# A change to a kernel

A Trainium2 kernel in Tile for eight cores. Each change is traced through the code before it is run; then its result is given, and at the end why.

## The inputs

From the reference program:

~~~python
D_MODEL = 2048
BATCH = 1
SEQ = 256
DEPTH = 2
CHUNK = 64
MIX_A = D_MODEL
MIX_B = D_MODEL
MIX = MIX_A + MIX_B
H_A = 8
DV_A = MIX_A // H_A
DK_A = DV_A // 2
QK_A = H_A * DK_A
H_B = 8
DB = MIX_B // H_B
CONV_W = 4
LRU_C = 8.0
EPS = 1e-6
SEG_SIZES = [2 * QK_A, MIX_A, MIX_A, MIX_A, H_A, H_A, MIX_B, MIX_B]
SPLIT_AT = [int(s) for s in np.cumsum(SEG_SIZES)[:-1]]
N_IN = int(sum(SEG_SIZES))
kernel_name = "hymba_style_mlstm_rglru_trunk"
_drawn_inputs = setup_float32
def setup_float32(seed: int = 0) -> dict:
    key = jax.random.key(0)
    ks = jax.random.split(key, 20)
    f32 = jnp.float32
    n = lambda k, shp: jax.random.normal(k, shp, f32)
    u_lam = jax.random.uniform(ks[13], (DEPTH, MIX_B), f32, 0.9, 0.999)
    s_lam = u_lam ** (1.0 / LRU_C)
    return {
        "x": n(ks[0], (BATCH, SEQ, D_MODEL)),
        "norm_g": 1.0 + 0.02 * n(ks[1], (DEPTH, D_MODEL)),
        "w_in": n(ks[2], (DEPTH, D_MODEL, N_IN)) * (D_MODEL ** -0.5),
        "i_bias": 0.1 * n(ks[3], (DEPTH, H_A)),
        "f_bias": jnp.linspace(3.0, 6.0, H_A, dtype=f32)[None, :] + 0.1 * n(ks[4], (DEPTH, H_A)),
        "qk_conv": n(ks[5], (DEPTH, CONV_W, 2 * QK_A)) * (CONV_W ** -0.5),
        "head_norm_g": 1.0 + 0.02 * n(ks[6], (DEPTH, MIX_A)),
        "lru_conv_w": n(ks[7], (DEPTH, CONV_W, MIX_B)) * (CONV_W ** -0.5),
        "lru_conv_b": 0.02 * n(ks[8], (DEPTH, MIX_B)),
        "w_a": n(ks[9], (DEPTH, H_B, DB, DB)) * (DB ** -0.5),
        "b_a": 0.02 * n(ks[10], (DEPTH, MIX_B)),
        "w_x": n(ks[11], (DEPTH, H_B, DB, DB)) * (DB ** -0.5),
        "b_x": 0.02 * n(ks[12], (DEPTH, MIX_B)),
        "lam": jnp.log(s_lam) - jnp.log1p(-s_lam),
        "w_out": n(ks[14], (DEPTH, MIX, D_MODEL)) * (MIX ** -0.5),
        "final_g": 1.0 + 0.02 * n(ks[15], (D_MODEL,)),
    }
def setup_float32(seed=0):
    import zlib
    import numpy as np
    out = dict(_drawn_inputs(seed))
    spreads = {}
    factors = {'i_bias': 27.637, 'head_norm_g': 4.782, 'b_a': 64.0, 'b_x': 39.946, 'final_g': 7.561}
    for name, (base, spread) in spreads.items():
        noise = np.random.default_rng([zlib.crc32(name.encode()), seed]).standard_normal(out[name].shape)
        drawn = base * np.exp(spread * noise) if base else spread * noise
        out[name] = __import__('jax').numpy.asarray(drawn.astype(out[name].dtype))
    for name, factor in factors.items():
        out[name] = (out[name] * factor).astype(out[name].dtype)
    return out
def setup_inputs():
    return {k: jnp.asarray(v).astype(jnp.bfloat16) for k, v in setup_float32(0).items()}
~~~

## The kernel

This version passes the check below.

~~~python
from concourse import mybir
import concourse.bass as bass
AF = mybir.ActivationFunctionType
ALU = mybir.AluOpType
F32 = mybir.dt.float32
BF = mybir.dt.bfloat16
AX = mybir.AxisListType
ET = mybir.EngineType
MESH = ("core_a", "core_b", "hbm")
EPS = 1e-6
QKSCALE = (128.0 ** -0.5) * 0.25
def input_shard_spec():
    return {
        "w_out": (None, None, MESH),
        "i_bias": (None, MESH),
        "f_bias": (None, MESH),
        "head_norm_g": (None, MESH),
        "lru_conv_w": (None, None, MESH),
        "lru_conv_b": (None, MESH),
        "w_a": (None, MESH, None, None),
        "b_a": (None, MESH),
        "w_x": (None, MESH, None, None),
        "b_x": (None, MESH),
        "lam": (None, MESH),
        "final_g": (MESH,),
    }
def kernel(tc, ins, outs):
    nc = tc.nc
    out = outs[0]
    w_in, w_out = ins["w_in"], ins["w_out"]
    x = ins["x"][0]
    V, A, G, T, S = nc.vector, nc.scalar, nc.gpsimd, nc.tensor, nc.sync
    from contextlib import ExitStack
    with ExitStack() as st:
        cp = st.enter_context(tc.sbuf_pool(name="cp", bufs=1))
        ps = st.enter_context(tc.psum_pool(name="ps", bufs=1))
        def tile(shape, dt, name):
            return cp.tile(shape, dt, name=name)
        def pproj(shape, dt=F32):
            return ps.tile(shape, dt, name="proj", tag="proj", bufs=4)
        def pmix(shape, dt=F32):
            return ps.tile(shape, dt, name="mix", tag="mix", bufs=4)
        st.enter_context(tc.manual_schedule(engines={ET.PE, ET.Activation, ET.SP, ET.DVE, ET.Pool}))
        def t4k():
            return cp.tile([128, 2048], BF, name="t4k", tag="t4k", bufs=3)
        onesb = tile([128, 128], BF, "onesb")
        V.memset(onesb[:], 1.0)
        xt = [t4k(), t4k()]
        def x_half(eng, tb, i):
            eng.dma_start(out=xt[tb][:, i * 1024:(i + 1) * 1024], in_=x[tb * 128:(tb + 1) * 128, i * 1024:(i + 1) * 1024])
        x_half(S, 0, 0)
        prow = tile([128, 128], BF, "prow")
        grow = tile([16, 128], BF, "grow")
        A.dma_start(out=grow[:], in_=ins["norm_g"][0].rearrange("(j p) -> j p", p=128))
        x_half(S, 0, 1)
        x_half(A, 1, 0)
        ident = tile([128, 128], F32, "ident")
        G.memset(ident[:], 0.0)
        G.affine_select(out=ident[:], in_=ident[:], compare_op=ALU.not_equal, fill=1.0,
                        base=0, pattern=[[-1, 128]], channel_multiplier=1)
        identb = tile([128, 128], BF, "identb")
        V.tensor_copy(identb[:], ident[:])
        pid = nc.sync.partition_id()
        pid_v = nc.vector.partition_id()
        rx, send = {}, {}
        for tb in range(2):
            for h in "ba":
                rx[h, 0, tb] = rx[h, 1, tb] = tile([128, 8, 2, 128], BF, f"rx{h}{tb}")
                for l in range(2):
                    send[h, l, tb] = tile([128, 2, 128], BF, f"tx{h}{l}{tb}")
            rx["x", 0, tb] = rx["x", 1, tb] = tile([128, 8, 260], BF, f"rxx{tb}")
            for l in range(2):
                send["x", l, tb] = tile([128, 260], BF, f"txx{l}{tb}")
        gmine = tile([128, 2, 2, 16], BF, "gmine")
        gsend = tile([128, 8, 2, 2, 2], BF, "gsend")
        gall = tile([128, 8, 2, 2, 2], BF, "gall")
        keys = [k for k in rx if k[0] != "x" or k[2] == 0] + [(h, l, 1) for l in range(2) for h in ("xl", "xh")] + ["g"]
        cc = st.enter_context(tc.collective(
            replica_groups=[list(range(8))],
            shared_outs=[rx[h, 0, tb][:] for h in "bax" for tb in range(2)] + [gall[:]], sems=len(keys)))
        sem = dict(zip(keys, cc.sems))
        def xhalves(t):
            return t.rearrange("p r c -> p (r c)").rearrange("p (i r c) -> p i r c", i=2, c=130)
        def gather(h, l, tb):
            lo, hi = {"xl": (0, 130), "xh": (130, 260)}.get(h, (0, 258))
            src, dst = send[h[0], l, tb][:], rx[h[0], l, tb][:]
            if h[0] == "x":
                src = src[:, lo:hi]
                dst = xhalves(dst)[:, lo // 130] if len(h) == 2 else dst[:, :, lo:hi]
            else:
                src = src.rearrange("p a b -> p (a b)")
                dst = dst.rearrange("p r a b -> p r (a b)")
            i32 = mybir.dt.int32
            inc = cc.remote_dma_broadcast_einops(dst.bitcast(i32), src.bitcast(i32), remote_sem=sem[h, l, tb], repeat="R p f -> S p R f")
            cc.wait_inc(sem[h, l, tb], inc, acquire=[dst])
        def gather_g():
            G.tensor_copy(gsend[:].rearrange("p s l j h -> p s (l j) h"), gmine[:].rearrange("p l j (h s) -> p s (l j) h", h=2))
            src, dst = gsend[:].rearrange("p s l j h -> p s (l j h)"), gall[:].rearrange("p r l j h -> p r (l j h)")
            i32 = mybir.dt.int32
            inc = cc.remote_dma_broadcast_einops(dst.bitcast(i32), src.bitcast(i32), remote_sem=sem["g"], rearrange="R P S F -> S P R F")
            cc.wait_inc(sem["g"], inc, acquire=[dst])
        wdma = []
        hold = []
        def sync_dep(d, on):
            tc.add_manual_dep(d.ins, on.ins.name, mybir.DependencyInfo(
                mybir.DependencyClass.Sync, mybir.DependencyReason.DATA), reason="pace")
        def load(dst, src, small=False):
            d = S.dma_start(out=dst, in_=src)
            if len(wdma) >= 3:
                sync_dep(d, wdma[-3])
            for h in hold:
                sync_dep(d, h)
            hold.clear()
            if not small:
                wdma.append(d)
        C_XB, C_CB, C_BA, C_BX, C_LAM, C_HG, C_QK, C_G1 = 0, 16, 20, 24, 28, 32, 36, 52
        NP = 54
        G.dma_start(out=prow[0:16, :], in_=ins["lru_conv_w"].rearrange("l k (s p) -> (l k s) p", p=128))
        for i, nm in enumerate(["lru_conv_b", "b_a", "b_x", "lam", "head_norm_g"]):
            G.dma_start(out=prow[16 + 4 * i:20 + 4 * i, :], in_=ins[nm].rearrange("l (s p) -> (l s) p", p=128))
        ifb = tile([1, 2, 2], BF, "ifb")
        for i, nm in enumerate(["i_bias", "f_bias"]):
            G.dma_start(out=ifb[:, i, :], in_=ins[nm].rearrange("(o l) c -> o (l c)", o=1))
        xs_tok = tile([128, 2, 256], BF, "xs_tok")
        fg = tile([128, 256], BF, "fg")
        W = {}
        def wload(dst, src, parts=2, which=None):
            n = dst.shape[1] // parts
            for i in which or range(parts):
                load(dst[:, i * n:(i + 1) * n], src[:, i * n:(i + 1) * n])
        def win_src(l, off, n):
            return w_in[l, :, bass.ds(pid * n + off, n)].rearrange("(j p) c -> p j c", p=128)
        def wslot(shape):
            return cp.tile(shape, BF, name="wbig", tag="wbig", bufs=10)
        for l in range(2):
            W["xb", l] = wslot([128, 16, 256])
            W["vg", l] = wslot([128, 16, 258])
            W["qk", l] = wslot([128, 16, 2, 128])
            for nm in ["o", "zb", "za", "ob", "oa"]:
                W[nm, l] = wslot([128, 16, 256])
            W["a", l] = tile([128, 2, 256], BF, f"wa{l}")
            W["x", l] = tile([128, 2, 256], BF, f"wx{l}")
        def load_vg(l, lo, hi, small=False):
            load(W["vg", l][:, lo:hi, 0:256], win_src(l, 2048, 256)[:, lo:hi], small)
        def load_group(nm, l):
            if nm == "ob":
                wo_src = w_out[l].rearrange("(j p) c -> p j c", p=128)
                wload(W[nm, l], wo_src[:, 16:32], 2 - l)
            elif nm == "ax":
                load(W["a", l][:], ins["w_a"][l, 0].rearrange("(k p) c -> p k c", p=128), True)
                load(W["x", l][:], ins["w_x"][l, 0].rearrange("(k p) c -> p k c", p=128), True)
            elif nm == "vg":
                for j in range(0, 16, 4):
                    load_vg(l, j, j + 4, j % 8 == 0)
            elif nm == "k":
                wload(W["qk", l][:, :, 1, :], win_src(l, 1024, 128))
            elif nm == "qo":
                for i in range(2):
                    wload(W["qk", l][:, :, 0, :], win_src(l, 0, 128), which=[i])
                    wload(W["o", l], win_src(l, 4096, 256), which=[i])
            else:
                wload(W[nm, l], win_src(l, {"xb": 8208, "zb": 10256, "za": 6144}[nm], 256), 1 if (nm, l) == ("za", 1) else 2)
        def xb0(i):
            load(W["xb", 0][:, 4 * i:4 * i + 4], win_src(0, 8208, 256)[:, 4 * i:4 * i + 4], i < 3)
        xb0(0)
        x_half(S, 1, 1)
        xb0(1)
        for l in range(2):
            S.dma_start(out=gmine[:, l], in_=w_in[l, bass.ds(pid * 256, 256), 8192:8208].rearrange("(j p) c -> p j c", p=128))
        xb0(2)
        xb0(3)
        S.dma_start(out=prow[36:52, :], in_=ins["qk_conv"].rearrange("l k (two c) -> (l k two) c", two=2)[:, bass.ds(pid * 128, 128)])
        S.dma_start(out=prow[52:54, :], in_=ins["norm_g"][1, bass.ds(pid * 256, 256)].rearrange("(j p) -> j p", p=128))
        for nm in ("vg", "ax", "k", "qo", "zb", "za", "ob"):
            load_group(nm, 0)
        def load_oa(l, lo, hi):
            load(W["oa", l][:, lo:hi], w_out[l].rearrange("(j p) c -> p j c", p=128)[:, lo:hi])
        load_oa(0, 0, 9)
        def xb1(lo, hi):
            load(W["xb", 1][:, lo:hi], win_src(1, 8208, 256)[:, lo:hi])
        U = tile([128, 128], F32, "U")
        G.memset(U[:], 1.0)
        G.affine_select(out=U[:], in_=U[:], compare_op=ALU.is_ge, fill=0.0,
                        base=0, pattern=[[1, 128]], channel_multiplier=-1)
        mask = tile([128, 128], F32, "mask")
        G.memset(mask[:], 0.0)
        G.affine_select(out=mask[:], in_=mask[:], compare_op=ALU.is_ge, fill=1e30,
                        base=0, pattern=[[1, 128]], channel_multiplier=-1)
        gather_g()
        ones = tile([128, 128], F32, "ones")
        V.memset(ones[:], 1.0)
        epsc = tile([128, 1], F32, "epsc")
        V.memset(epsc[:], EPS)
        onecol = tile([128, 1], BF, "onecol")
        V.memset(onecol[:], 1.0)
        mhalf = tile([128, 2], F32, "mhalf")
        V.memset(mhalf[:], -0.5)
        tiny = tile([128, 1], F32, "tiny")
        V.memset(tiny[:], 1e-37)
        lnq = tile([128, 1], F32, "lnq")
        V.memset(lnq[:], -1.3862943611198906)
        vext, xpad = [], []
        for l in range(2):
            ve = tile([128, 2, 257], BF, f"vext{l}")
            V.memset(ve[:, :, 256:257], 1.0)
            vext.append(ve)
            d = {}
            for nm in ("qk", "xb"):
                t = tile([128, 2, 260], BF, f"pad{nm}{l}")
                V.memset(t[:, :, 0:4], 0.0)
                d[nm] = t
            xpad.append(d)
        low = tile([128, 128], F32, "low")
        V.memset(low[:], -1e30)
        A.preload_act_table_set("natural_log_exp_and_others")
        pw = pmix([128, 128])
        def warm(n):
            for i in range(n):
                T.matmul(pw[:], onesb[:], onesb[:], start=True, stop=True)
        warm(22)
        gcol = tile([128, 16], F32, "gcol")
        pg = pmix([128, 16], BF)
        T.transpose(pg[:], grow[:], identb[0:16, 0:16])
        V.tensor_copy(gcol[:], pg[:])
        uT0 = [tile([128, 16, 128], BF, f"uT0{tb}") for tb in range(2)]
        ssq = tile([128, 2, 2], F32, "ssq0")
        ssx = tile([128, 2], F32, "ssx")
        def square_x(tb):
            junk = t4k()
            for i in range(2):
                A.activation(junk[:, i * 1024:(i + 1) * 1024], xt[tb][:, i * 1024:(i + 1) * 1024], AF.Square, accum_out=ssq[:, tb, i:i + 1])
        def sum_x(tb):
            V.tensor_add(ssx[:, tb:tb + 1], ssq[:, tb, 0:1], ssq[:, tb, 1:2])
            return ssx[:, tb:tb + 1]
        def load_x(tb, qs=range(4)):
            for q in qs:
                pt = (pproj, pmix)[tb]([128, 4, 128], BF)
                for jj in range(4):
                    j = q * 4 + jj
                    T.transpose(pt[:, jj, :], xt[tb][:, j * 128:(j + 1) * 128], identb[:])
                if (tb, q) == (1, 0):
                    for jj in range(4):
                        A.activation(uT0[tb][:, jj, :], pt[:, jj, :], AF.Copy, scale=gcol[:, jj:jj + 1])
                    continue
                V.tensor_tensor(uT0[tb][:, q * 4:q * 4 + 4, :], pt[:],
                                gcol[:, q * 4:q * 4 + 4].unsqueeze(2).to_broadcast([128, 4, 128]), op=ALU.mult)
        square_x(0)
        load_x(0)
        P = tile([128, NP], F32, "P")
        sp = tile([128, 4], F32, "sp")
        t4 = tile([128, 4], F32, "t4")
        sp4 = tile([128, 4], F32, "sp4")
        hb = tile([128, 8], F32, "hb")
        hg = tile([128, 4], F32, "hg")
        ifbf = tile([128, 2, 2], F32, "ifbf")
        def col(c):
            return P[:, c:c + 1]
        def params():
            pp = pmix([128, NP], BF)
            T.transpose(pp[:], prow[0:NP, :], identb[0:NP, 0:NP])
            V.tensor_copy(P[:], pp[:])
            pi = pmix([128, 4])
            T.matmul(pi[:], onesb[0:1, :], ifb[:].rearrange("o i l -> o (i l)"), start=True, stop=True)
            V.tensor_copy(ifbf[:], pi[:].rearrange("p (i l) -> p l i", i=2))
        def params_soft():
            lam = P[:, C_LAM:C_LAM + 4]
            V.scalar_tensor_tensor(t4[:], lam, -1.0, lam, op0=ALU.mult, op1=ALU.min)
            V.tensor_scalar(sp[:], lam, -1.0, 0.0, op0=ALU.mult, op1=ALU.max)
            V.tensor_scalar(hb[:], P[:, C_BA:C_BA + 8], 0.5, None, op0=ALU.mult)
            V.tensor_scalar(hg[:], P[:, C_HG:C_HG + 4], 0.5, None, op0=ALU.mult)
        def params_act():
            A.activation(t4[:], t4[:], AF.Exp)
            A.activation(t4[:], t4[:], AF.Ln, bias=1.0)
            A.preload_act_table_set("exp_and_others")
        def params_post():
            V.tensor_add(sp[:], sp[:], t4[:])
            V.tensor_scalar(sp4[:], sp[:], 4.0, None, op0=ALU.mult)
        x1h = tile([128, 2, 256], BF, "x1h")
        def tl(shape, dt, name, bufs=2):
            return cp.tile(shape, dt, name=name, tag=name, bufs=bufs)
        class Pair:
            def __init__(self, b0, b1):
                self.l, self.bs = b0.l, (b0, b1)
                self.pq = [None, None]
                self.pad = xpad[self.l]["qk"]
            def proj(self, i, lo, hi):
                if lo == 0:
                    self.pq[i] = pproj([128, 2, 128])
                for blk in self.bs:
                    for j in range(lo, hi):
                        T.matmul(self.pq[i][:, blk.tb, :], W["qk", self.l][:, j, i, :], blk.uT(j),
                                 start=j == 0 and blk.tb == 0, stop=j == 15 and blk.tb == 1)
            def padded(self, i):
                V.tensor_tensor(self.pad[:, i, 4:260], self.pq[i][:].rearrange("p b c -> p (b c)"),
                                rbs[self.l][:].rearrange("p b c -> p (b c)"), op=ALU.mult)
            def convq(self, k):
                if k == 0:
                    self.xq = tl([128, 256], F32, "xq")
                o = self.xq[:]
                src, w = self.pad[:, 0, 1 + k:257 + k], col(C_QK + 8 * self.l + 2 * k)
                if k == 0:
                    V.tensor_scalar(o, src, w, None, op0=ALU.mult)
                else:
                    V.scalar_tensor_tensor(o, src, w, o, op0=ALU.mult, op1=ALU.add)
            def convk(self):
                t = self.kt = tl([128, 4, 256], F32, "kt", 1)
                for k in range(4):
                    A.activation(t[:, k, :], self.pad[:, 1, 1 + k:257 + k], AF.Copy, scale=col(C_QK + 8 * self.l + 2 * k + 1))
                for a, b in ((0, 1), (2, 3), (0, 2)):
                    G.tensor_add(t[:, a, :], t[:, a, :], t[:, b, :])
                self.pc = t[:, 0, :]
            def act(self, i):
                if i == 1:
                    self.th = tl([128, 2, 256], F32, "thqk")
                A.activation(self.th[:, i, :], self.pc if i else self.xq[:], AF.Tanh, scale=0.5)
            def post(self, i):
                if i == 1:
                    self.qk = tl([128, 2, 256], BF, "qkT")
                V.scalar_tensor_tensor(self.qk[:, i, :], self.th[:, i, :], 1.0, self.pc if i else self.xq[:], op0=ALU.add, op1=ALU.mult)
                for blk in self.bs:
                    blk.qk = self.qk[:, :, blk.c0:blk.c1]
        rbs = [tile([128, 2, 128], F32, f"rb{l}") for l in range(2)]
        class Block:
            def __init__(self, l, tb, uT, prev=None):
                self.l, self.tb, self.uT, self.prev = l, tb, uT, prev
                self.c0, self.c1 = tb * 128, (tb + 1) * 128
                self.wd = 128 * (tb + 1)
            def proj(self, nm, ss=range(2), lo=0, hi=16):
                wt = W[nm, self.l]
                if 0 in ss and lo == 0:
                    self.pp = pproj([128, 2, 128])
                for s in ss:
                    for j in range(lo, hi):
                        w = wt[:, j, s, :] if len(wt.shape) == 4 else wt[:, j, s * 128:(s + 1) * 128]
                        T.matmul(self.pp[:, s, :], w, self.uT(j), start=j == 0, stop=j == 15)
            def projj(self, nm, lo, hi):
                wt = W[nm, self.l]
                if lo == 0:
                    self.pp = pproj([128, 2, 128])
                for j in range(lo, hi):
                    for s in range(2):
                        T.matmul(self.pp[:, s, :], wt[:, j, s * 128:(s + 1) * 128], self.uT(j), start=j == 0 and s == 0, stop=j == 15 and s == 1)
            def projh(self, nm, h):
                if h == 0:
                    self.pp = pproj([128, 2, 128])
                for j in range(h, 16, 2):
                    for s in range(2):
                        T.matmul(self.pp[:, s, :], W[nm, self.l][:, j, s * 128:(s + 1) * 128], self.uT(j),
                                 start=j == 0 and s == 0, stop=j == 15 and s == 1)
            def rms(self, ssum):
                ms = self.ms = tl([128, 1], F32, "ms")
                V.tensor_scalar(ms[:], ssum, 1.0 / 2048.0, EPS, op0=ALU.mult, op1=ALU.add)
                self.rc = tl([128, 1], F32, "rc")
                G.tensor_tensor(self.rc[:], ms[:], mhalf[:, 0:1], op=ALU.pow)
            def rms_post(self):
                self.hr = tl([128, 1], F32, "hr")
                V.tensor_scalar(self.hr[:], self.rc[:], 0.5, None, op0=ALU.mult)
                self.dg = tl([128, 2, 128], BF, "dg")
                V.tensor_scalar(self.dg[:, 0, :], ident[:], self.rc[:], None, op0=ALU.mult)
                V.scalar_tensor_tensor(self.dg[:, 1, :], ident[:], self.rc[:], self.dg[:, 0, :], op0=ALU.mult, op1=ALU.subtract)
            def rbc(self):
                prb = pmix([128, 128])
                for i in range(2):
                    T.matmul(prb[:], onesb[:], self.dg[:, i, :], start=i == 0, stop=i == 1)
                rb = rbs[self.l][:, self.tb]
                A.activation(rb, prb[:], AF.Copy)
                self.rb2 = rb.unsqueeze(1).to_broadcast([128, 2, 128])
            def pad(self, nm):
                V.tensor_tensor(xpad[self.l][nm][:, :, 4 + self.c0:4 + self.c1], self.pp[:], self.rb2, op=ALU.mult)
            def convb(self, ks=range(4)):
                l, c0, pad = self.l, self.c0, xpad[self.l]["xb"]
                if 0 in ks:
                    self.xc = tl([128, 2, 128], BF, "xc")
                    self.xa = tl([128, 2, 128], F32, "xa")
                xc, xa = self.xc, self.xa
                for k in ks:
                    for s in range(2):
                        src, w = pad[:, s, c0 + 1 + k:c0 + 129 + k], col(C_XB + 8 * l + 2 * k + s)
                        if k == 0:
                            V.tensor_scalar(xa[:, s, :], src, w, col(C_CB + 2 * l + s), op0=ALU.mult, op1=ALU.add)
                        else:
                            V.scalar_tensor_tensor((xc if k == 3 else xa)[:, s, :], src, w, xa[:, s, :], op0=ALU.mult, op1=ALU.add)
            def gates(self):
                self.gates_mm()
                self.gates_act()
            def gates_mm(self):
                l, xc = self.l, self.xc
                self.pg = []
                for wt in (W["a", l], W["x", l]):
                    pg = pmix([128, 2, 128])
                    self.pg.append(pg)
                    for s in range(2):
                        for k in range(2):
                            T.matmul(pg[:, s, :], wt[:, k, s * 128:(s + 1) * 128], xc[:, k, :], start=k == 0, stop=k == 1)
            def gates_act(self):
                l = self.l
                self.tr = tl([128, 2, 128], F32, "tr")
                self.ti = tl([128, 2, 128], F32, "ti")
                for pg, t, b0 in ((self.pg[0], self.tr, 0), (self.pg[1], self.ti, 4)):
                    for s in range(2):
                        A.activation(t[:, s, :], pg[:, s, :], AF.Tanh, scale=0.5, bias=hb[:, b0 + 2 * l + s:b0 + 2 * l + s + 1])
            def gates_b(self):
                aa = self.aa = tl([128, 2, 128], F32, "aa")
                tq = self.tq = tl([128, 2, 128], F32, "tq")
                tr = self.tr
                for s in range(2):
                    V.tensor_scalar(tr[:, s, :], tr[:, s, :], 1.0, sp4[:, 2 * self.l + s:2 * self.l + s + 1], op0=ALU.add, op1=ALU.mult)
                A.activation(aa[:], tr[:], AF.Exp, scale=-1.0)
                A.activation(tq[:], tr[:], AF.Tanh)
            def gates_post(self):
                ti, aa, tq, xc = self.ti, self.aa, self.tq, self.xc
                a2 = self.a2 = tl([128, 2, 128], F32, "a2")
                G.tensor_mul(ti[:], ti[:], xc[:])
                G.tensor_add(ti[:], ti[:], xc[:])
                V.tensor_mul(a2[:], aa[:], aa[:])
                V.scalar_tensor_tensor(a2[:], a2[:], 1.0, tq[:], op0=ALU.add, op1=ALU.mult)
            def lru_ln(self):
                A.activation(self.a2[:], self.a2[:], AF.Ln, bias=tiny[:])
            def lru_exp(self):
                A.activation(self.a2[:], self.a2[:], AF.Exp, scale=0.5, bias=lnq[:])
                G.tensor_mul(self.ti[:], self.ti[:], self.a2[:])
            def scan(self, ss=range(2)):
                if 0 in ss:
                    self.hB = tl([128, 2, 128], F32, "hB")
                for s in ss:
                    init = 0.0 if self.tb == 0 else self.prev.hB[:, s, 127:128]
                    V.tensor_tensor_scan(self.hB[:, s, :], self.aa[:, s, :], self.ti[:, s, :], init, op0=ALU.mult, op1=ALU.add)
            def gatecols(self):
                l = self.l
                wt = W["vg", l][:].rearrange("p (r j) c -> p r j c", j=2)
                V.tensor_copy(wt[:, :, :, 256:258], gall[:, :, l])
            def vg(self, g2, lo=0, hi=16):
                l = self.l
                if lo == 0:
                    self.pv = pproj([128, 258])
                pv = self.pv
                for j in range(lo, hi):
                    T.matmul(pv[:], self.uT(j), W["vg", l][:, j, :], start=j == 0, stop=j == 15)
            def vg_post(self, g2):
                self.v_out()
                self.g_out(g2)
            def v_out(self):
                A.activation(vext[self.l][:, self.tb, 0:256], self.pv[:, 0:256], AF.Copy, scale=self.rc[:])
            def g_out(self, g2):
                l, pv = self.l, self.pv
                V.scalar_tensor_tensor(g2[:, :, self.tb], pv[:, 256:258], self.rc[:], ifbf[:, l, :], op0=ALU.mult, op1=ALU.add)
            def rmat(self, g2, lf):
                tb = self.tb
                ul = tl([128, 128], F32, "ul")
                R = self.R = tl([128, 129], F32, "R")
                V.tensor_scalar(ul[:], U[:, 0:128], lf[:, tb:tb + 1], None, op0=ALU.mult)
                V.tensor_scalar(R[:, 128:129], lf[:, tb:tb + 1], -1.0, None, op0=ALU.mult)
                yield
                V.scalar_tensor_tensor(R[:, 0:128], ident[:], g2[:, 0, tb:tb + 1], ul[:], op0=ALU.mult, op1=ALU.subtract)
                yield
            def decay(self):
                self.pa = pmix([128, 129])
                T.matmul(self.pa[:], ones[:], self.R[:], start=True, stop=True)
            def decay_post(self):
                tb, prev, pa = self.tb, self.prev, self.pa
                PT = self.PT = tl([128, 256], F32, "PT")
                mbc = self.mbc = tl([128, 129], F32, "mbc")
                j2 = tl([128, 128], F32, "j2")
                V.tensor_tensor_reduce(j2[:], pa[:, 0:128], ident[:], 1.0, 0.0, ALU.mult, ALU.add, mbc[:, 128:129])
                init = 0.0
                if tb == 1:
                    sh = tl([128, 2], F32, "sh")
                    V.tensor_scalar(sh[:], prev.mbc[:, 127:129], prev.ntot[:], None, op0=ALU.subtract)
                    init = sh[:, 0:1]
                else:
                    self.ntot = tl([128, 1], F32, "ntot")
                    V.tensor_copy(self.ntot[:], pa[:, 128:129])
                yield
                V.tensor_tensor_scan(mbc[:, 0:128], low[:], pa[:, 0:128], init, op0=ALU.max, op1=ALU.max)
                yield
                E = self.E = tl([128, 128], F32, "E")
                V.scalar_tensor_tensor(E[:], mbc[:, 0:128], mbc[:, 128:129], mask[:], op0=ALU.subtract, op1=ALU.max)
                yield
                if tb == 1:
                    A.activation(PT[:, 128:256], mbc[:, 0:128], AF.Exp, scale=-1.0, bias=sh[:, 1:2])
                A.activation(PT[:, 0:128], E[:], AF.Exp, scale=-1.0)
                yield
            def floor(self, i2):
                em = self.em = tl([128, 1], F32, "em")
                j2 = tl([128, 128], F32, "j2")
                V.tensor_tensor_reduce(j2[:], self.E[:], ident[:], -2.0, 0.0, ALU.mult, ALU.add, em[:])
                yield
                V.tensor_scalar(em[:], em[:], i2[:, self.tb:self.tb + 1], 87.0, op0=ALU.add, op1=ALU.min)
                A.activation(em[:], em[:], AF.Exp)
                yield
            def score(self):
                wd = self.wd
                pS = pmix([128, 256])
                T.matmul(pS[:, 0:128], self.qk[:, 1, :], self.qk[:, 0, :], start=True, stop=True)
                if self.tb == 1:
                    T.matmul(pS[:, 128:256], self.prev.qk[:, 1, :], self.qk[:, 0, :], start=True, stop=True)
                self.pS = pS
            def score_post(self):
                wd, pS = self.wd, self.pS
                self.sc = tl([128, 256], BF, "sc")
                V.scalar_tensor_tensor(self.sc[:, 0:wd], pS[:, 0:wd], QKSCALE, self.PT[:, 0:wd], op0=ALU.mult, op1=ALU.mult)
            def ogate(self, lo=0, hi=16):
                if lo == 0:
                    self.po = pproj([128, 256])
                for j in range(lo, hi):
                    T.matmul(self.po[:], self.uT(j), W["o", self.l][:, j, :], start=j == 0, stop=j == 15)
            def ogate_post(self):
                self.to = tl([128, 256], F32, "to")
                A.activation(self.to[:], self.po[:], AF.Tanh, scale=self.hr[:])
            def numer(self):
                l, tb = self.l, self.tb
                pn = pmix([128, 257])
                if tb == 1:
                    T.matmul(pn[:], self.sc[:, 128:256], vext[l][:, 0, :], start=True, stop=False)
                T.matmul(pn[:], self.sc[:, 0:128], vext[l][:, tb, :], start=tb == 0, stop=True)
                self.pn = pn
            def numer_post(self):
                pn = self.pn
                hh = self.hh = tl([128, 256], F32, "hh")
                V.scalar_tensor_tensor(hh[:], self.to[:], 1.0, pn[:, 0:256], op0=ALU.add, op1=ALU.mult)
                yield
                bs = tl([128, 6], F32, "bs")
                V.bn_stats(bs[:], hh[:])
                yield
                d2 = tl([128, 1], F32, "d2")
                V.tensor_scalar(d2[:], pn[:, 256:257], pn[:, 256:257], self.em[:], op0=ALU.mult, op1=ALU.max)
                mv = self.mv = tl([128, 2], F32, "mv")
                V.bn_aggr(mv[:], bs[:])
                V.tensor_scalar(d2[:], d2[:], 4.0 * EPS, None, op0=ALU.mult)
                yield
                V.tensor_scalar(d2[:], mv[:, 1:2], d2[:], self.ms[:], op0=ALU.add, op1=ALU.mult)
                rs = self.rs = tl([128, 1], F32, "rs")
                G.tensor_tensor(rs[:], d2[:], mhalf[:, 0:1], op=ALU.pow)
                yield
            def za(self, lo=0, hi=16):
                if lo == 0:
                    self.pz = pproj([128, 256])
                for j in range(lo, hi):
                    T.matmul(self.pz[:], self.uT(j), W["za", self.l][:, j, :], start=j == 0, stop=j == 15)
            def za_act(self):
                self.ta = tl([128, 256], F32, "ta")
                A.activation(self.ta[:], self.pz[:], AF.Tanh, scale=self.hr[:])
            def za_post(self):
                self.zp = tl([128, 256], F32, "zp")
                V.scalar_tensor_tensor(self.zp[:], self.ta[:], 1.0, self.pz[:], op0=ALU.add, op1=ALU.mult)
            def hz(self):
                self.ya = tl([128, 256], BF, "ya")
                V.scalar_tensor_tensor(self.ya[:], self.hh[:], self.mv[:, 0:1], self.zp[:], op0=ALU.subtract, op1=ALU.mult)
            def ya_mul(self):
                V.tensor_scalar(self.ya[:], self.ya[:], self.rs[:], None, op0=ALU.mult)
            def ya_send(self):
                l, tb = self.l, self.tb
                pt = [pmix([128, 128], BF) for s in range(2)]
                for s in range(2):
                    T.transpose(pt[s][:], self.ya[:, s * 128:(s + 1) * 128], identb[:])
                sd = send["a", l, tb]
                A.activation(sd[:, 0, :], pt[0][:], AF.Copy, scale=hg[:, 2 * l:2 * l + 1])
                d = V.tensor_scalar(sd[:, 1, :], pt[1][:], hg[:, 2 * l + 1:2 * l + 2], None, op0=ALU.mult)
                gather("a", l, tb)
                return d
            def zgate(self, h):
                zz = self.zz = tl([128, 2, 128], BF, "zz" + h)
                V.tensor_tensor(zz[:], self.pp[:], self.rb2, op=ALU.mult)
            def zgate_act(self, h):
                zz = self.zz
                tz = self.tz = tl([128, 2, 128], BF, "tz" + h)
                A.activation(tz[:], zz[:], AF.Tanh, scale=0.5)
            def branch(self, h):
                val = self.hB
                zz, tz = self.zz, self.tz
                zv = tl([128, 2, 128], BF, "zv" + h)
                V.tensor_mul(zv[:], zz[:], val[:])
                yield
                d = V.scalar_tensor_tensor(send[h, self.l, self.tb][:], tz[:], 1.0, zv[:], op0=ALU.add, op1=ALU.mult)
                gather(h, self.l, self.tb)
                yield d
        def logf(g2):
            af = tl([128, 2], F32, "af")
            f = g2[:, 1, :]
            V.scalar_tensor_tensor(af[:], f, -1.0, f, op0=ALU.mult, op1=ALU.min)
            return af
        def logs(af):
            A.preload_act_table_set("natural_log_exp_and_others")
            A.activation(af[:], af[:], AF.Exp)
            A.activation(af[:], af[:], AF.Ln, bias=1.0)
        def logf_post(g2, af):
            lf = tl([128, 2], F32, "lf")
            V.scalar_tensor_tensor(lf[:], g2[:, 1, :], 0.0, af[:], op0=ALU.min, op1=ALU.subtract)
            i2 = tl([128, 2], F32, "i2")
            V.tensor_scalar(i2[:], g2[:, 0, :], -2.0, None, op0=ALU.mult)
            return lf, i2
        def ksrc(l, tb):
            return [(W["o" + h, l], 2 * R + s, rx[h, l, tb][:, R, s, :]) for h in ("ba", "ab")[tb] for R in range(8) for s in range(2)]
        def out0_res(tb):
            po = [pproj([128, 128]) for s in range(2)]
            for s in range(2):
                T.matmul(po[s][:], xs_tok[:, tb, s * 128:(s + 1) * 128], identb[:], start=True, stop=False)
            return po
        def out0_mm(po, tb, lo, hi, ss=range(2)):
            ks = ksrc(0, tb)
            for s in ss:
                for i in range(lo, hi):
                    w, j, y = ks[i]
                    T.matmul(po[s][:], w[:, j, s * 128:(s + 1) * 128], y, start=False, stop=i == 31)
        sqs = [tile([128, 2, 128], BF, f"sq{tb}") for tb in range(2)]
        def out0_post(po, tb, ss=range(2)):
            c0, c1 = tb * 128, (tb + 1) * 128
            sd = send["x", 0, tb]
            for s in ss:
                o = s * (128, 130)[tb]
                A.activation(sqs[tb][:, s, :], po[s][:], AF.Square)
                V.tensor_scalar(sd[:, o:o + 128], po[s][:], col(C_G1 + s), None, op0=ALU.mult)
            for s in ss:
                A.activation(x1h[:, s, c0:c1], po[s][:], AF.Copy)
        def out0_send(tb, ss=range(2)):
            sd = send["x", 0, tb]
            pss = pmix([128, 1])
            for s in ss:
                T.matmul(pss[:], sqs[tb][:, s, :], onecol[:], start=s == ss[0], stop=s == ss[-1])
            o = 256 if tb == 0 else 130 * ss[0] + 128
            d = V.tensor_copy(sd[:, o:o + 2].bitcast(F32), pss[:])
            gather("x" if tb == 0 else ("xl", "xh")[ss[0]], 0, tb)
            return d
        def sumsq(l, tb):
            t = tile([128, 1], F32, f"ss{l}{tb}")
            rv = rx["x", l, tb][:]
            v = xhalves(rv)[:, :, :, 128:130].rearrange("p i r c -> p (i r) c") if tb == 1 else rv[:, :, 256:258]
            V.tensor_reduce(t[:], v.bitcast(F32).rearrange("p r b -> p b r"), axis=AX.X, op=ALU.add)
            return t
        def fin_mm(tb, c0, n, pf=None, lo=0, hi=32):
            if pf is None:
                pf = pproj([128, n])
                first = True
                for s in range(c0 // 128, (c0 + n) // 128):
                    o = s * 128 - c0
                    T.matmul(pf[:, o:o + 128], x1h[:, s, tb * 128:(tb + 1) * 128], identb[:], start=first, stop=False)
                    first = False
            for i, (w, j, y) in list(enumerate(ksrc(1, tb)))[lo:hi]:
                T.matmul(pf[:], y, w[:, j, c0:c0 + n], start=False, stop=i == 31)
            return pf
        def fin_post(pf, tb, c0, n, acc, o=0):
            sd = send["x", 1, tb]
            sj = tl([128, n], BF, f"sj{n}")
            A.activation(sj[:], pf[:], AF.Square, accum_out=acc)
            return V.tensor_mul(sd[:, o:o + n], pf[:], fg[:, c0:c0 + n])
        def fin_half(pf, i):
            sd = send["x", 1, 1]
            return fin_post(pf, 1, i * 128, 128, sd[:, 130 * i + 128:130 * i + 130].bitcast(F32), 130 * i)
        def fin_norm(tb):
            t = sumsq(1, tb)
            rf = tile([128, 1], F32, f"rf{tb}")
            A.activation(rf[:], t[:], AF.Abs_reciprocal_sqrt, scale=1.0 / 2048.0, bias=epsc[:])
            return rf
        def fin_out(tb, rf, parts, engs):
            of = t4k()
            rv = rx["x", 1, tb][:]
            c = 0
            for i, m in enumerate(parts):
                cols = slice(c * 256, (c + m) * 256)
                o = of[:, cols].rearrange("p (r c) -> p r c", c=256)
                if tb == 0:
                    V.tensor_scalar(o, rv[:, c:c + m, 0:256], rf[:], None, op0=ALU.mult)
                else:
                    src = xhalves(rv)[:, :, c:c + m, 0:128].rearrange("p i r c -> p r i c")
                    V.tensor_scalar(o.rearrange("p r (i c) -> p r i c", i=2), src, rf[:], None, op0=ALU.mult)
                engs[i % len(engs)].dma_start(out=out[0, tb * 128:(tb + 1) * 128, cols], in_=of[:, cols])
                c += m
        def back(b0, b1, g2, after, fill):
            af = logf(g2)
            qk = Pair(b0, b1)
            qk.proj(1, 0, 8)
            b0.gates_post()
            b1.gates()
            qk.proj(1, 8, 16)
            b1.gates_b()
            logs(af)
            qk.padded(1)
            qk.convk()
            b1.gates_post()
            b0.lru_ln()
            b1.lru_ln()
            lf, i2 = logf_post(g2, af)
            r0, r1 = b0.rmat(g2, lf), b1.rmat(g2, lf)
            next(r0)
            next(r0)
            next(r1)
            b0.lru_exp()
            b1.lru_exp()
            qk.proj(0, 0, 8)
            b0.ogate(0, 8)
            b1.ogate(0, 8)
            qk.proj(0, 8, 16)
            qk.padded(0)
            next(r1)
            qk.convq(0)
            b0.ogate(8, 16)
            b0.decay()
            b1.decay()
            d0, d1 = b0.decay_post(), b1.decay_post()
            A.preload_act_table_set("exp_and_others")
            qk.act(1)
            qk.convq(1)
            next(d0)
            next(d0)
            qk.convq(2)
            next(d0)
            qk.convq(3)
            qk.act(0)
            next(d0)
            b1.ogate(8, 16)
            next(d1)
            next(d1)
            qk.post(1)
            next(d1)
            next(d1)
            qk.post(0)
            b0.ogate_post()
            b1.ogate_post()
            b0.projj("zb", 0, 16)
            b1.projj("zb", 0, 5)
            b0.score()
            b1.score()
            b0.scan()
            b0.score_post()
            b0.zgate("b")
            b0.zgate_act("b")
            b1.score_post()
            f0, f1 = b0.floor(i2), b1.floor(i2)
            for f in (f0, f1, f0, f1):
                next(f)
            b1.projj("zb", 5, 10)
            b0.numer()
            b0.za()
            b0.za_act()
            n0, br = b0.numer_post(), b0.branch("b")
            for step in (n0, n0, n0, br, n0):
                next(step)
            after("b", 0, next(br))
            b0.za_post()
            b1.numer()
            n1 = b1.numer_post()
            next(n1)
            b0.hz()
            next(n1)
            b0.ya_mul()
            next(n1)
            b1.za()
            b1.za_act()
            b1.projj("zb", 10, 12)
            next(n1)
            after("a", 0, b0.ya_send())
            b1.za_post()
            b1.hz()
            b1.ya_mul()
            b1.scan([0])
            b1.projj("zb", 12, 16)
            fill(0)
            after("a", 1, b1.ya_send())
            b1.scan([1])
            b1.zgate("b")
            b1.zgate_act("b")
            fill(1)
            br = b1.branch("b")
            next(br)
            after("b", 1, next(br))
        A0 = Block(0, 0, lambda j: uT0[0][:, j, :])
        A1 = Block(0, 1, lambda j: uT0[1][:, j, :], A0)
        g20 = tile([128, 2, 2], F32, "g20")
        load_x(1, [0, 1])
        A0.projj("xb", 0, 4)
        A0.rms(sum_x(0))
        load_x(1, [2, 3])
        square_x(1)
        A1.projj("xb", 0, 4)
        A0.projj("xb", 4, 8)
        A1.projj("xb", 4, 8)
        A1.rms(sum_x(1))
        A0.rms_post()
        A0.projj("xb", 8, 12)
        A1.projj("xb", 8, 12)
        params()
        params_soft()
        A0.gatecols()
        A0.projj("xb", 12, 16)
        A1.projj("xb", 12, 16)
        A1.rms_post()
        for tb in range(2):
            V.tensor_copy(xs_tok[:, tb, :], xt[tb][:, bass.ds(pid_v * 256, 256)])
        A0.rbc()
        A0.pad("xb")
        A0.vg(g20, 0, 4)
        A1.rbc()
        params_act()
        A0.convb()
        A1.vg(g20, 0, 4)
        A1.pad("xb")
        A1.convb()
        params_post()
        for i in range(1, 4):
            A0.vg(g20, 4 * i, 4 * i + 4)
            if i < 3:
                A1.vg(g20, 4 * i, 4 * i + 4)
        A0.vg_post(g20)
        A0.gates()
        A1.vg(g20, 12, 16)
        A1.vg_post(g20)
        A0.gates_b()
        def after0(h, tb, d):
            hold.append(d)
            if (h, tb) == ("b", 0):
                load_oa(0, 9, 14)
            elif (h, tb) == ("a", 0):
                load_oa(0, 14, 16)
                xb1(0, 1)
            elif (h, tb) == ("a", 1):
                xb1(1, 2)
            else:
                xb1(2, 7)
        po0 = []
        def fill0(part):
            if part == 0:
                po0.extend(out0_res(0))
                out0_mm(po0, 0, 0, 16, [0])
                out0_mm(po0, 0, 0, 4, [1])
            else:
                out0_mm(po0, 0, 4, 16, [1])
        def u1(tb):
            if tb == 1:
                return lambda j: xhalves(rx["x", 0, tb][:])[:, j % 2, j // 2, 0:128]
            return lambda j: rx["x", 0, tb][:, j // 2, (j % 2) * 128:(j % 2 + 1) * 128]
        B0 = Block(1, 0, u1(0))
        B1 = Block(1, 1, u1(1), B0)
        back(A0, A1, g20, after0, fill0)
        out0_mm(po0, 0, 16, 28)
        out0_mm(po0, 0, 28, 32)
        out0_post(po0, 0)
        po1 = out0_res(1)
        out0_mm(po1, 1, 0, 4)
        hold.append(out0_send(0))
        xb1(7, 12)
        xb1(12, 16)
        B0.gatecols()
        out0_mm(po1, 1, 4, 32, [0])
        out0_post(po1, 1, [0])
        out0_mm(po1, 1, 4, 12, [1])
        hold.append(out0_send(1, [0]))
        out0_mm(po1, 1, 12, 32, [1])
        out0_post(po1, 1, [1])
        g21 = tile([128, 2, 2], F32, "g21")
        B0.projj("xb", 0, 4)
        hold.append(out0_send(1, [1]))
        load_vg(1, 0, 4)
        load_vg(1, 4, 8)
        load_vg(1, 8, 16)
        for nm in ("ax", "k", "qo", "zb", "za", "ob"):
            load_group(nm, 1)
        load_oa(1, 0, 7)
        B0.rms(sumsq(0, 0)[:])
        B0.rms_post()
        B0.projj("xb", 4, 16)
        B1.projh("xb", 0)
        B0.rbc()
        B0.pad("xb")
        B1.projh("xb", 1)
        B1.rms(sumsq(0, 1)[:])
        B0.convb(range(0, 2))
        B1.rms_post()
        B0.convb(range(2, 4))
        B0.vg(g21, 0, 8)
        B1.vg(g21, 0, 8)
        B1.rbc()
        B1.pad("xb")
        B1.convb()
        B0.vg(g21, 8, 16)
        B0.vg_post(g21)
        B0.gates()
        B1.vg(g21, 8, 16)
        B1.v_out()
        B0.gates_b()
        B1.g_out(g21)
        pf0 = []
        def fill1(part):
            if part == 0:
                pf0.append(fin_mm(0, 0, 256, None, 0, 10))
            else:
                fin_mm(0, 0, 256, pf0[0], 10, 16)
        def after1(h, tb, d):
            hold.append(d)
            if (h, tb) == ("b", 0):
                load_oa(1, 7, 12)
            elif (h, tb) == ("a", 0):
                load_oa(1, 12, 16)
            elif (h, tb) == ("a", 1):
                load(fg[:], ins["final_g"][:].partition_broadcast(128))
        back(B0, B1, g21, after1, fill1)
        A.preload_act_table_set("abs_reciprocal_sqrt_and_small")
        sd = send["x", 1, 0]
        fin_post(fin_mm(0, 0, 256, pf0[0], 16, 32), 0, 0, 256, sd[:, 256:258].bitcast(F32))
        gather("x", 1, 0)
        pfa = fin_mm(1, 0, 128, None, 0, 16)
        pfb = fin_mm(1, 128, 128, None, 0, 16)
        fin_half(fin_mm(1, 0, 128, pfa, 16, 32), 0)
        gather("xl", 1, 1)
        rf0 = fin_norm(0)
        fin_half(fin_mm(1, 128, 128, pfb, 16, 32), 1)
        gather("xh", 1, 1)
        fin_out(0, rf0, (4, 4), [S])
        fin_out(1, fin_norm(1), (2, 2, 2, 2), [S, A])
~~~

## The check

Each version is built for the chip and then run in the instruction-level simulator with its race detector on. The run must end, and the outputs must be finite and agree with the reference within bounds. A version can fail by a data race, a semaphore race, a deadlock, NaN or inf, wrong values, a read of memory that it has not written, or a refusal by the build. The simulator fills memory that was never written with NaN and refuses most reads of bytes that still belong to an earlier tile. Tile gives a tile its slot at its first write; tiles of one tag take their slots in the order in which the code first writes them, while other ready work may be reordered; a deadlock over slots is found when the kernel is built. The race detector takes semaphore waits and drains, with what follows from them, as order. Queue order serves between TensorE's matmuls and transposes, except in the row-tile case below; on another engine it does not order a compute instruction's write after an earlier compute instruction's read, whatever the distance. It also counts as data races, when nothing orders them, two engines on one PSUM bank and 32-partition quadrant, reads included; two matmuls from different row tiles of one tiling mode into one bank and quadrant; and two Pool instructions in which different Q7 cores both read or both write the same 16 partitions, the cores being counted from each operand's start partition. A wait on an engine's compute instruction covers its earlier compute instructions. Most reads of SBUF or PSUM bytes last written under another tensor's name are refused, padding included.

## Change 1, to the kernel above

~~~diff
--- before.py
+++ after.py
@@ -8,6 +8,7 @@
 ET = mybir.EngineType
 MESH = ("core_a", "core_b", "hbm")
 EPS = 1e-6
+HW = 132
 QKSCALE = (128.0 ** -0.5) * 0.25
 def input_shard_spec():
     return {
@@ -68,9 +69,9 @@
                 rx[h, 0, tb] = rx[h, 1, tb] = tile([128, 8, 2, 128], BF, f"rx{h}{tb}")
                 for l in range(2):
                     send[h, l, tb] = tile([128, 2, 128], BF, f"tx{h}{l}{tb}")
-            rx["x", 0, tb] = rx["x", 1, tb] = tile([128, 8, 260], BF, f"rxx{tb}")
+            rx["x", 0, tb] = rx["x", 1, tb] = tile([128, 8, 2 * HW], BF, f"rxx{tb}")
             for l in range(2):
-                send["x", l, tb] = tile([128, 260], BF, f"txx{l}{tb}")
+                send["x", l, tb] = tile([128, 2 * HW], BF, f"txx{l}{tb}")
         gmine = tile([128, 2, 2, 16], BF, "gmine")
         gsend = tile([128, 8, 2, 2, 2], BF, "gsend")
         gall = tile([128, 8, 2, 2, 2], BF, "gall")
@@ -80,13 +81,13 @@
             shared_outs=[rx[h, 0, tb][:] for h in "bax" for tb in range(2)] + [gall[:]], sems=len(keys)))
         sem = dict(zip(keys, cc.sems))
         def xhalves(t):
-            return t.rearrange("p r c -> p (r c)").rearrange("p (i r c) -> p i r c", i=2, c=130)
+            return t.rearrange("p r c -> p (r c)").rearrange("p (i r c) -> p i r c", i=2, c=HW)
         def gather(h, l, tb):
-            lo, hi = {"xl": (0, 130), "xh": (130, 260)}.get(h, (0, 258))
+            lo, hi = {"xl": (0, HW), "xh": (HW, 2 * HW)}.get(h, (0, 258))
             src, dst = send[h[0], l, tb][:], rx[h[0], l, tb][:]
             if h[0] == "x":
                 src = src[:, lo:hi]
-                dst = xhalves(dst)[:, lo // 130] if len(h) == 2 else dst[:, :, lo:hi]
+                dst = xhalves(dst)[:, lo // HW] if len(h) == 2 else dst[:, :, lo:hi]
             else:
                 src = src.rearrange("p a b -> p (a b)")
                 dst = dst.rearrange("p r a b -> p r (a b)")
@@ -607,7 +608,7 @@
             c0, c1 = tb * 128, (tb + 1) * 128
             sd = send["x", 0, tb]
             for s in ss:
-                o = s * (128, 130)[tb]
+                o = s * (128, HW)[tb]
                 A.activation(sqs[tb][:, s, :], po[s][:], AF.Square)
                 V.tensor_scalar(sd[:, o:o + 128], po[s][:], col(C_G1 + s), None, op0=ALU.mult)
             for s in ss:
@@ -617,24 +618,23 @@
             pss = pmix([128, 1])
             for s in ss:
                 T.matmul(pss[:], sqs[tb][:, s, :], onecol[:], start=s == ss[0], stop=s == ss[-1])
-            o = 256 if tb == 0 else 130 * ss[0] + 128
+            o = 256 if tb == 0 else HW * ss[0] + 128
             d = V.tensor_copy(sd[:, o:o + 2].bitcast(F32), pss[:])
             gather("x" if tb == 0 else ("xl", "xh")[ss[0]], 0, tb)
             return d
         def sumsq(l, tb):
             t = tile([128, 1], F32, f"ss{l}{tb}")
             rv = rx["x", l, tb][:]
-            v = xhalves(rv)[:, :, :, 128:130].rearrange("p i r c -> p (i r) c") if tb == 1 else rv[:, :, 256:258]
-            V.tensor_reduce(t[:], v.bitcast(F32).rearrange("p r b -> p b r"), axis=AX.X, op=ALU.add)
+            v = xhalves(rv)[:, :, :, 128:130 + 2 * l].rearrange("p i r c -> p (i r) c") if tb == 1 else rv[:, :, 256:258]
+            V.tensor_reduce(t[:], v.bitcast(F32), axis=AX.XY, op=ALU.add)
             return t
-        def fin_mm(tb, c0, n, pf=None, lo=0, hi=32):
+        def fin_mm(tb, c0, n, pf=None, lo=0, hi=32, pool=pproj):
             if pf is None:
-                pf = pproj([128, n])
-                first = True
-                for s in range(c0 // 128, (c0 + n) // 128):
-                    o = s * 128 - c0
-                    T.matmul(pf[:, o:o + 128], x1h[:, s, tb * 128:(tb + 1) * 128], identb[:], start=first, stop=False)
-                    first = False
+                pf = pool([128, n])
+                for s in range(c0 // 128, (c0 + n + 127) // 128):
+                    a, b = max(c0, s * 128), min(c0 + n, s * 128 + 128)
+                    T.matmul(pf[:, a - c0:b - c0], x1h[:, s, tb * 128:(tb + 1) * 128], identb[:, a - s * 128:b - s * 128],
+                             start=a == c0, stop=False)
             for i, (w, j, y) in list(enumerate(ksrc(1, tb)))[lo:hi]:
                 T.matmul(pf[:], y, w[:, j, c0:c0 + n], start=False, stop=i == 31)
             return pf
@@ -643,9 +643,13 @@
             sj = tl([128, n], BF, f"sj{n}")
             A.activation(sj[:], pf[:], AF.Square, accum_out=acc)
             return V.tensor_mul(sd[:, o:o + n], pf[:], fg[:, c0:c0 + n])
-        def fin_half(pf, i):
+        CUT = ((0, 96, pproj), (96, 32, pmix))
+        def fin_half(pfs, i):
             sd = send["x", 1, 1]
-            return fin_post(pf, 1, i * 128, 128, sd[:, 130 * i + 128:130 * i + 130].bitcast(F32), 130 * i)
+            for k, (c, n, pool) in enumerate(CUT):
+                pf = fin_mm(1, i * 128 + c, n, pfs[k], 16, 32)
+                o = HW * i + 128 + 2 * k
+                fin_post(pf, 1, i * 128 + c, n, sd[:, o:o + 2].bitcast(F32), HW * i + c)
         def fin_norm(tb):
             t = sumsq(1, tb)
             rf = tile([128, 1], F32, f"rf{tb}")
@@ -897,12 +901,11 @@
         sd = send["x", 1, 0]
         fin_post(fin_mm(0, 0, 256, pf0[0], 16, 32), 0, 0, 256, sd[:, 256:258].bitcast(F32))
         gather("x", 1, 0)
-        pfa = fin_mm(1, 0, 128, None, 0, 16)
-        pfb = fin_mm(1, 128, 128, None, 0, 16)
-        fin_half(fin_mm(1, 0, 128, pfa, 16, 32), 0)
+        pfs = [[fin_mm(1, i * 128 + c, n, None, 0, 16, pool) for c, n, pool in CUT] for i in range(2)]
+        fin_half(pfs[0], 0)
         gather("xl", 1, 1)
         rf0 = fin_norm(0)
-        fin_half(fin_mm(1, 128, 128, pfb, 16, 32), 1)
+        fin_half(pfs[1], 1)
         gather("xh", 1, 1)
         fin_out(0, rf0, (4, 4), [S])
         fin_out(1, fin_norm(1), (2, 2, 2, 2), [S, A])
~~~

### Trace

1. The diff, in order.
 - `HW = 132` replaces the half width 130.
 - `rxx{tb}` becomes [128, 8, 264] and `txx{l}{tb}` becomes [128, 264].
 - `xhalves` and `gather` use HW. The "xl" gather covers 0:132 and "xh" covers 132:264, while plain "x" stays 0:258.
 - `out0_post` and `out0_send` place half 1 at offset 132, with its sum at 260:262.
 - `sumsq` reads 128:130 + 2*l and reduces over `AX.XY`.
 - `fin_mm` takes a pool and cuts its residual matmuls by column range.
 - `CUT`, `fin_half` and the tail split each half into 96 columns (tag proj) and 32 columns (tag mix). Each part has its own sum, and `sj96`/`sj32` replace `sj128`.

2. Shapes of the receive view. `xhalves` flattens 8 * 264 = 2112 columns, and 2 * 8 * 132 = 2112, so the view is exact. Half i of rank r starts at 1056*i + 132*r. The last one (i=1, r=7) starts at 1980 and ends at 2112. `lo // HW` gives 0 and 1. As int32 a half is 66 words, and every offset is even, so the bitcasts divide. `u1(1)` and `fin_out` read 0:128 of each half, which still holds only values.

3. `fin_mm` residuals by hand.
 - (c0=0, n=256): s runs over range(0, 2). s=0 gives a=0, b=128, start True. s=1 gives a=128, b=256, start False. This matches the former flags.
 - (0, 96): s=0, a=0, b=96, `identb[:, 0:96]`.
 - (96, 32): range(0, 255//128 = 1), a=96, b=128, `identb[:, 96:128]` into pf columns 0:32, start True.
 - (128, 96): range(1, 351//128 = 2), a=128, b=224, `identb[:, 0:96]`.
 - (224, 32): range(1, 383//128 = 2), a=224, b=256, `identb[:, 96:128]`.
 Each group opens with one start, and stop falls at i == 31. The weight slice `w[:, j, c0:c0 + n]` matches those columns.

4. Do interleaved groups clear each other's written bits? The Trainium skill's PSUM page states that a first matmul clears the bits of the whole bank on the quadrants written. The four open tiles are two under proj and two under mix. Each tile is padded to a bank, and each tag has 4 slots, so all four lie in different banks. No clearing crosses groups.

5. Could the slots deadlock? Before the tail, `pf0` holds one proj slot until its `fin_post`, and two more proj tiles make three at most. The earlier mix tiles (scores, `pn`, the transposes of `ya_send`) have readers that were written earlier. Two mix slots become free without waiting on the new tiles. No cycle appears.

6. `fin_half` writes.
 - For i=0: k=0 multiplies into 0:96 with its sum at 128:130, and k=1 into 96:128 with its sum at 130:132.
 - For i=1: 132:228 with its sum at 260:262, and 228:260 with its sum at 262:264.
 Byte offsets of the sums are 256, 260, 520 and 524, all multiples of 4. `fg` is sliced at i*128 + c, as the columns require. All 264 columns of `send["x", 1, 1]` are written before the gathers; the layer 1 sends are complete. ScalarE and VectorE read the same PSUM tile in turn, and Tile orders the two engines on one bank.

7. `sumsq`. For l=1, tb=1 the view is [128, 16, 4] bf16. The (i r) merge works because 1056 = 8 * 132. As fp32 it is [128, 16, 2], and XY adds all 32 partial sums. For l=0 it is [128, 16, 1]. For tb=0 it is [128, 8, 1]. The output is [128, 1] in each case, and the values are the intended totals.

8. Growth in SBUF is 64 bytes in each receive tile and 8 bytes in each of four send tiles, before padding. The two `sj` tags together take what `sj128` took. This is small.

9. Who writes the two new columns in layer 0? `sumsq` widens only with l, so layer 0 does not consume them, but the gather has no such condition: `{"xl": (0, HW), "xh": (HW, 2 * HW)}`. For `send["x", 0, 1]`, the writers are `sd[:, o:o + 128]` with o = 0 and 132, giving 0:128 and 132:260, and `sd[:, o:o + 2]` with o = 128 and 260, giving 128:130 and 260:262. Columns 130:132 and 262:264 have no writer. There is no memset on `txx01`, and the layer 1 writes go to `txx11`, a separate tile.

10. Are those bytes read? `gather("xl", 0, 1)` takes `src[:, 0:132]`, so its broadcast sends int32 word 65, columns 130:132, on all 128 partitions. `gather("xh", 0, 1)` takes 132:264 and sends 262:264. Both DMAs source memory that this kernel has not written. With width 130, each gather ended exactly at its sum, and tb=0 still stops at 258 for 256 + 2 columns, so the exposure comes with the wider layout.

11. Does the NaN reach arithmetic? The landed words sit at 130:132 of each received half. Layer 0 readers take 0:128 (`u1`) and 128:130 (`sumsq`), and the layer 1 gathers overwrite the whole half before `sumsq(1, 1)`. So no value depends on them. If the simulator judged only values, the int32 copy would pass silently. The check, however, names a read of unwritten memory as a failure in itself, and the source of the broadcast is such a read.

12. Weighing. The tail split, PSUM banks, sums and indices hold. The one fault is the layer 0 gather of two unwritten columns per half, certain on every schedule and first met at `gather("xl", 0, 1)`. The remaining doubt is whether an int32 copy of unused padding is refused. The forecast is a refused read of never-written memory.

Verdict before the run: it reads memory that it has not written, or goes out of bounds (chance of passing: 35 in 100).

### Result

The version read memory that it had not written, or went out of bounds.

~~~text
concourse.bass_interp.WorkerFailure: Worker process crashed during simulation: 1 (exit code 1), 2 (exit code 1), 3 (exit code 1), 4 (exit code 1), 5 (exit code 1), 6 (exit code 1), 7 (exit code 1), 8 (exit code 1)
Worker 1 raised RuntimeError: Attempt to read data for sbuf tensor txx01_139 (id: 29) accessed memory that's partially uninitialized
(The other workers' errors are in this exception's `raised`, and on stderr.)
~~~

## Trying a fix

Steps 9 and 10 found this fault. The message's `txx01_139` is `send["x", 0, 1]`, whose columns 130:132 and 262:264 are unwritten. A repair must keep layer 0's half gathers to 130 columns at the new offsets; narrowing source and destination needs no filler write.

~~~diff
--- before.py
+++ after.py
@@ -84,9 +84,9 @@
             return t.rearrange("p r c -> p (r c)").rearrange("p (i r c) -> p i r c", i=2, c=HW)
         def gather(h, l, tb):
-            lo, hi = {"xl": (0, HW), "xh": (HW, 2 * HW)}.get(h, (0, 258))
+            lo, hi = {"xl": (0, 130 + 2 * l), "xh": (HW, HW + 130 + 2 * l)}.get(h, (0, 258))
             src, dst = send[h[0], l, tb][:], rx[h[0], l, tb][:]
             if h[0] == "x":
                 src = src[:, lo:hi]
-                dst = xhalves(dst)[:, lo // HW] if len(h) == 2 else dst[:, :, lo:hi]
+                dst = xhalves(dst)[:, lo // HW, :, 0:hi - lo] if len(h) == 2 else dst[:, :, lo:hi]
             else:
                 src = src.rearrange("p a b -> p (a b)")
~~~

Layer 0 sends 0:130 and 132:262, all written; its readers need no more. Layer 1 still sends all 132 columns of each half. The 65 and 66 int32 words divide evenly. The layer 0 destination becomes strided by rank, as the plain `x` destination already is. What remains is the part of the run that the first fault hid: the `AX.XY` sums, the 96/32 split and its PSUM banks. Steps 3 to 7 support those, so a pass is likely. Chance of passing: 86 in 100.

The patched version passed the check.

The pass confirms that the refused read is gone and that the tail split holds in the simulator; the patched version was not run on a chip. The patch cures the fault and gives up no part of the change. "A repair must keep layer 0's half gathers to 130 columns" is false: zeroing 130:132 and 262:264 of `send["x", 0, 1]` before the gathers would also serve. No run tested either changed line alone.

## Why change 1 failed

The deciding rule comes from the check: a version can fail by a read of memory that it has not written, here the source of the broadcast, whether or not a value depends on it. Before the change, the 130 columns of each half were 128 values and a two-column sum, so the range sent was the range written.

By the code, a chip would give right outputs even without the repair, since the layer 0 readers skip the extra word and the layer 1 gather overwrites it before `sumsq(1, 1)` (not run on a chip).

The trace in hindsight. The forecast was right. Step 9 decided it by listing the writers of `send["x", 0, 1]` against the gather's range, and step 10 followed the bare columns into the broadcast; both hold. The result settles the doubt left in step 12: the check does refuse a copy of unused padding. Step 6 is loose where it has all 264 columns written before the gathers: `gather("xl", 1, 1)` comes before `fin_half(pfs[1], 1)` writes 132:264, but each gather sends only its own half, which is written before it. Step 11's account of harmless values stands by the code, since the first run stopped at the read. The pass of the patched version bears out step 12's view that the tail split, banks, sums and indices hold. The stated 35 per cent chance of passing was generous for a read that the check names as a failure.

To carry over. When a shared message width grows because one layer needs an extra field, list for every layer that uses the same send path which columns its source tile has written, and compare that with the full range sent.
